# A change to a kernel

A Trainium2 kernel in raw Bass. Each change is traced through the code before it is run; then its result is given, and at the end why.

## The inputs

From the reference program:

~~~python
D_MODEL = 1024
BATCH = 1
SEQ = 1024
DEPTH = 1
DEC_BATCH = 8
DEC_SEQ = 8
PAST_LEN = 4096
PAGE_SIZE = 128
N_META = 16
MLA_HEADS = 8
MLA_Q_RANK = 256
MLA_KV_RANK = 128
MLA_NOPE = 64
MLA_ROPE = 32
MLA_V = 64
MLA_WIDTH = MLA_HEADS * MLA_V
MLA_SCALE = (MLA_NOPE + MLA_ROPE) ** -0.5
ROPE_THETA = 10000.0
Q_BLOCK = 128
HG_HEADS = 4
HG_DK = 128
HG_DV = 128
HG_WIDTH = HG_HEADS * HG_DV
HG_CHUNK = 64
N_EXPERTS = 64
TOP_K = 8
D_EXPERT = 256
D_SHARED = 256
ROUTED_SCALE = 2.5
MOE_BLOCK = 128
NORM_EPS = 1e-6
ALPHA = (2.0 * DEPTH) ** 0.25
BETA = (8.0 * DEPTH) ** -0.25
IN_SPLITS = (MLA_Q_RANK, MLA_KV_RANK, MLA_ROPE, HG_HEADS * HG_DK, HG_HEADS * HG_DK,
             HG_WIDTH, HG_WIDTH, D_MODEL, D_MODEL)
D_IN = MLA_Q_RANK + MLA_KV_RANK + MLA_ROPE + 2 * HG_HEADS * HG_DK + 2 * HG_WIDTH + 2 * D_MODEL
kernel_name = 'hybrid_mla_hgrn2_moe_step'
~~~

The reference program's inputs, by name, type and shape:

~~~text
x_prompt: float32 [1, 1024, 1024]
x_sample: float32 [8, 8, 1024]
cache_mla_ckv: float32 [1, 320, 128, 128]
cache_mla_krope: float32 [1, 320, 128, 32]
state_hgrn: float32 [1, 8, 4, 128, 128]
page_table: int32 [8, 32]
meta_tokens: float32 [16, 1024]
hg_lb_logits: float32 [2, 512]
w_in: float32 [1, 1024, 4512]
q_norm: float32 [1, 256]
kv_norm: float32 [1, 128]
w_uq: float32 [1, 256, 768]
w_uk: float32 [1, 128, 8, 64]
w_uv: float32 [1, 128, 8, 64]
hg_norm: float32 [1, 128]
w_br_mla: float32 [1, 512, 1024]
w_br_hg: float32 [1, 512, 1024]
w_out: float32 [1, 1024, 1024]
ln1_g: float32 [1, 1024]
ln1_b: float32 [1, 1024]
router_w: float32 [1, 1024, 64]
router_bias: float32 [1, 64]
w_exp_gate: float32 [1, 64, 1024, 256]
w_exp_up: float32 [1, 64, 1024, 256]
w_exp_down: float32 [1, 64, 256, 1024]
w_sh_gate: float32 [1, 1024, 256]
w_sh_up: float32 [1, 1024, 256]
w_sh_down: float32 [1, 256, 1024]
ln2_g: float32 [1, 1024]
ln2_b: float32 [1, 1024]
~~~

## The kernel

This version passes the check below. Parts that the changes do not touch are left out, as marked.

~~~python
import concourse.bass as bass
from concourse import mybir
from contextlib import ExitStack
import numpy as np
F32 = mybir.dt.float32
F32R = mybir.dt.float32r
BF16 = mybir.dt.bfloat16
I32 = mybir.dt.int32
ALU = mybir.AluOpType
ACT = mybir.ActivationFunctionType
AX = mybir.AxisListType
DM, SEQ, N_META, SAMPLES, NEW, PAST, PAGE = 1024, 1024, 16, 8, 8, 4096, 128
HEADS, NOPE, ROPE, VDIM, QRANK, CKV = 8, 64, 32, 64, 256, 128
HGH, HGD = 4, 128
EXPERTS, TOPK, DEXP = 64, 8, 256
# ... lines 16 to 20 left out
TP = N_META + SEQ
TS = SAMPLES * NEW
T = TP + TS
NT = -(-T // 128)
LAST = T - 128 * (NT - 1)
TAIL = TP - 128 * (NT - 1)
NCH = 3
CH = T // NCH
KD = DM // 128
C_Q, C_KV, C_KR = 0, QRANK, QRANK + CKV
C_HQ = C_KR + ROPE
C_HF = C_HQ + HGH * HGD
# ... lines 33 to 37 left out
CAP = 160
MAIN, REST = 128, CAP - 128
VCAP = -(-T // CAP) * CAP
KOVER = VCAP // CAP - 1
SLOTS = EXPERTS * VCAP
LAYERS = VCAP // CAP
# ... lines 44 to 46 left out
class Arena:
    def __init__(self, tensor, words):
        self.tensor, self.words, self.at = tensor, words, 0
    def take(self, *shape):
        n = int(np.prod(shape))
        v = self.tensor[:, self.at:self.at + n]
        self.at += n
        assert self.at <= self.words, (self.at, self.words)
        if len(shape) == 2:
            v = v.rearrange("p (a b) -> p a b", a=shape[0])
        if len(shape) == 3:
            v = v.rearrange("p (a b c) -> p a b c", a=shape[0], b=shape[1])
        if len(shape) == 4:
            v = v.rearrange("p (a b c d) -> p a b c d", a=shape[0], b=shape[1], c=shape[2])
        return v
class Steps:
    def __init__(self, eng, sem):
        self.eng, self.sem, self.n = eng, sem, 0
# ... lines 65 to 73 left out
def stage_latents(nc, S, I, O):
    arena, split, PS = S.arena, S.split, S.psum
    HI, LO = 0, 1
    QK, RING = KD // 4, 6
# ... lines 78 to 81 left out
    raw = S.early[:, 0:RING * QK * CH].rearrange("p (r n) -> p r n", r=RING)
# ... lines 83 to 94 left out
    sem = S.sem
    raw_in = [sem(f"l_r{j}") for j in range(RING)]
    w_in, consts, w_small, ones_ready = [sem(f"l_w{j}") for j in range(4)], sem("l_consts"), sem("l_wsmall"), sem("l_ones")
    x_hi, x_lo, w_hi, w_lo = sem("l_xhi"), sem("l_xlo"), sem("l_whi"), sem("l_wlo")
    full, act_free, dve_free = sem("l_full"), sem("l_actf"), sem("l_dvef")
# ... lines 100 to 151 left out
        for dst, src in ((cosT, I["c_cos"]), (sinT, I["c_sin"]),
                         (gq, I["q_norm"][0].rearrange("(j p) -> p j", p=128)),
                         (gkv, I["kv_norm"].rearrange("a p -> p a")),
                         (S.wuk, I["w_uk"][0].rearrange("c h n -> c (h n)")),
                         (S.wuv, I["w_uv"][0].rearrange("c h v -> c (h v)")),
                         (wq.rearrange("p j n -> p (j n)"), I["w_uq"])):
# ... lines 158 to 160 left out
    def _(pe):
# ... lines 162 to 174 left out
        for t, (kind, n, a) in enumerate(order):
# ... lines 176 to 199 left out
            elif kind == "rows":
                pe.wait_ge(c_ready, 9)
                pe.wait_ge(kr_ready, NCH)
                dst, w, first, m, p = row_banks[a]
                src = S.ckvT if w == CKV else S.krT[0:ROPE]
# ... lines 205 to 215 left out
    def _(act):
# ... lines 217 to 229 left out
        for t, (kind, n, a) in enumerate(order):
# ... lines 231 to 256 left out
            elif kind == "rows":
                dst, w, first, m, p = row_banks[a]
# ... lines 259 to 310 left out
def stage_prompt_attention(nc, S, I, O):
    arena, PS, sem = S.arena, S.psum, S.sem
    mark = arena.at
# ... lines 314 to 330 left out
    at, last_in, waits_for, turn = [], [None] * 4, [], 0
# ... lines 332 to 341 left out
    def parts(w):
        return range(2 if UNITS[w][1] >= 4 else 1)
# ... lines 344 to 372 left out
    def _(sp):
# ... lines 374 to 376 left out
        full = 128 * (NT - 1)
        for dst, dsts, src in ((O[2], O[5], S.ckv_rows), (O[3], O[6], S.kr_rows)):
# ... lines 379 to 412 left out
    def _(pe):
# ... lines 414 to 467 left out
        def factors(m):
            name = ("f", m)
            pe.wait_ge(diag_ready, 2 * m + 2)
            await_bank(pe, name)
            for e in range(2):
                ins = pe.matmul(PS[VDIM * e:VDIM * (e + 1), bank(name), 0:128], ones, diag[:, (2 * m + e) % 4], start=True, stop=True)
            ins.then_inc(staged, 1)
# ... lines 475 to 566 left out
    arena.at = mark
def stage_sample_attention(nc, S, I, O):
    arena, PS, sem = S.arena, S.psum, S.sem
    mark = arena.at
# ... lines 571 to 573 left out
    REST = LAST
# ... lines 575 to 668 left out
    def _(pe):
        def turn_keys(k):
            n, hf, s = k // 2, k % 2, (k // 2) % 2
# ... lines 672 to 712 left out
        def values(k):
            n, hf, s = k // 2, k % 2, (k // 2) % 2
# ... lines 715 to 839 left out
    def _(dve):
# ... lines 841 to 853 left out
        take_unit(dve, dve.tensor_copy, ("rest",), pT[0:REST, 3], PS[0:REST, bank(("rest",))])
# ... lines 855 to 860 left out
        def maxima(k):
            for y in range(HB):
                dve.wait_ge(sc_full, HB * k + y + 1)
                dve.tensor_reduce(gmax[:, k % 2, y:y + 1], PS[:, y], AX.X, ALU.max).then_inc(g_maxed, 1)
            dve.wait_ge(g_maxed, HB * (k + 1))
            dve.tensor_reduce(NM[:, k // 2, k % 2:k % 2 + 1], gmax[:, k % 2], AX.X, ALU.max, negate=True).then_inc(maxed, 1)
        def pair_maximum(n):
            dve.wait_ge(maxed, 2 * n + 2)
            dve.wait_ge(rest_maxed, 1)
            dve.tensor_reduce(nM[:, n:n + 1], NM[:, n], AX.X, ALU.min).then_inc(pair_max, 1)
# ... lines 871 to 912 left out
        dve.tensor_copy(S.mlaT[:, :, 128 * (NT - 1):T], PS[:, 0, 0:4 * LAST].rearrange("p (a t) -> p a t", a=4)).then_inc(m_done, 1)
    S.close(block)
    arena.at = mark
def stage_recurrence_inputs(nc, S, I, O):
    arena, split, PS, sem = S.arena, S.split, S.psum, S.sem
    HI, LO = 0, 1
    PRODUCTS = ((HI, HI), (HI, LO), (LO, HI))
    GROUPS = 2 * HGH
    RING = 3
    x = [split.take(KD, T) for _ in (HI, LO)]
    w = split.take(4, 2, KD * 128)
    raw = arena.take(RING, KD * 128)
    sig = arena.take(512)
    logits, lb = arena.take(2, HGH), arena.take(3, HGH)
    raw_in, small_in = [sem(f"h_r{j}") for j in range(RING)], sem("h_small")
    rounded, parted, near_read = sem("h_hi"), sem("h_lo"), sem("h_nr")
# ... lines 929 to 945 left out
    def _(sp):
        for q, (kind, p) in enumerate(pieces):
            if q >= RING:
                sp.wait_ge(parted, q - RING + 1)
            if kind == "x":
                src = I["x_tiles"][p]
            elif p < 8:
                src = I["w_rows"][:, KD * 128 * p:KD * 128 * (p + 1)]
            else:
                src = I["w_cols"][p - 5]
            sp.dma_start(raw[:, q % RING], src).then_inc(raw_in[q % RING], 16)
# ... lines 957 to 960 left out
    def _(pe):
        for g in range(2):
            for i in range(NT):
                u = NT * g + i
                if u >= 4:
                    first = u - 4
                    pe.wait_ge(row_free[first // NT], first % NT + 1)
                if g == 0:
                    pe.wait_ge(parted, number["x", i] + 1)
                for k in range(KD):
                    p = 4 * g + k // 2
                    if i == 0 and k % 2 == 0:
                        pe.wait_ge(parted, number["w", p] + 1)
# ... lines 974 to 980 left out
        for g in range(GROUPS):
            pe.wait_ge(parted, number["w", 8 + g] + 1)
# ... lines 983 to 994 left out
    def _(act):
        def round_piece(*piece):
            kind, p = piece
            q = number[piece]
            act.wait_ge(raw_in[q % RING], 16 * (q // RING + 1))
# ... lines 1000 to 1007 left out
            act.copy(part(piece, HI), loaded(piece)).then_inc(rounded, 1)
# ... lines 1009 to 1031 left out
        for g in range(GROUPS):
            act.wait_ge(group_full, g + 1)
            if g % 2:
                act.activation(col3(S.hf[:, g // 2]), bank3(g), ACT.Sigmoid).then_inc(group_free[1], 1)
            else:
                act.copy(col3(S.hq[:, g // 2]), bank3(g)).then_inc(group_free[0], 1)
# ... lines 1038 to 1040 left out
    def _(dve):
        own = Steps(dve, own_s)
        def part_piece(*piece):
            dve.wait_ge(rounded, number[piece] + 1)
            dve.tensor_tensor(part(piece, LO), loaded(piece), part(piece, HI).bitcast(F32), ALU.subtract).then_inc(parted, 1)
# ... lines 1046 to 1077 left out
def stage_recurrence(nc, S, I, O):
    arena, PS, sem = S.arena, S.psum, S.sem
    mark = arena.at
# ... lines 1081 to 1121 left out
    def _(sp):
# ... lines 1123 to 1127 left out
        sp.dma_start(O[4][0, 0].rearrange("h d v -> d h v"), state).then_inc(state_out, 16)
        sp.dma_start(O[7][0].rearrange("s h d v -> d (s h) v"), samp.rearrange("p s h v -> p (s h) v")).then_inc(state_out, 16)
# ... lines 1130 to 1280 left out
    def _(act):
        def bring(c, n=128):
# ... lines 1283 to 1291 left out
            act.activation(h3(K[:, c % 4], n), S.hf[:, :, cols], ACT.Copy, bias=1.0, scale=-1.0).then_inc(in_ready, 1)
# ... lines 1293 to 1306 left out
        def keep_out(c, n=128):
            act.wait_ge(t_full, c + 1)
            act.copy(S.hq[:, :, 128 * c:128 * c + n], h3(PS[:, 6], n)).then_inc(t_copied, 1)
# ... lines 1310 to 1360 left out
    def _(dve):
        own = Steps(dve, partial)
        def take_level(b, l, full, n=128, only=None):
            dve.wait_ge(lv_full[b], full)
# ... lines 1365 to 1481 left out
    arena.at = mark
def stage_merge(nc, S, I, O):
    arena, split, PS, sem = S.arena, S.split, S.psum, S.sem
    HI, LO = 0, 1
    BR, RING, WR = 4, 3, 3
    J = 2 * KD
    GATE, WORDS = KD * 128, (KD + BR) * 128
# ... lines 1489 to 1491 left out
    raw = arena.take(RING, WORDS)
    sg = arena.take(2, CH)
    raw_in = [sem(f"m_r{j}") for j in range(RING)]
    rounded, parted, rows_hi, rows_lo = sem("m_hi"), sem("m_lo"), sem("m_bhi"), sem("m_blo")
    branch_full, gate_full, sig_ready, gated, unit_done, table_set = (sem("m_" + n) for n in ("bf", "gf", "sig", "gated", "done", "table"))
    S.wout_in = sem("m_wout")
# ... lines 1498 to 1525 left out
    def _(sp):
        for q, piece in enumerate(pieces):
            kind, a = piece
            if q >= RING:
                sp.wait_ge(parted, q - RING + 1)
            if kind == "x":
                n, ks = halves(a)
                src = I["x_cols"][n][:, ks]
            else:
                j, cut = a % J, span(kind)
                src = I["w_merge"][j // 2][:, WORDS * (j % 2) + cut.start:WORDS * (j % 2) + cut.stop]
            sp.dma_start(loaded(piece), src).then_inc(raw_in[q % RING], 16)
            if kind == "w" and a in (8, 12, 16, 20):
                k = 2 * (a // 4 - 2)
                sp.dma_start(S.wout[:, k:k + 2].rearrange("p k n -> p (k n)"), I["w_out"][:, DM * k:DM * (k + 2)]).then_inc(S.wout_in, 16)
            if kind == "w" and a == 24:
                sp.dma_start(S.table, I["c_table"]).then_inc(table_set, 16)
        sp.wait_ge(table_set, 16)
    @block.tensor
    def _(pe):
        def branch(u):
# ... lines 1547 to 1550 left out
            pe.wait_ge(parted, number["w" if u else "wb", u] + 1)
# ... lines 1552 to 1558 left out
        def gate(u):
            n, j = u // J, u % J
            pe.wait_ge(parted, number["w" if u else "wg", u] + 1)
            if u >= 4:
                pe.wait_ge(sig_ready, u - 3)
            for k in range(KD):
                if j == 0 and k % (KD // 2) == 0:
                    pe.wait_ge(parted, number["x", 2 * n + 2 * k // KD] + 1)
# ... lines 1567 to 1586 left out
    def _(act):
        def round_piece(*piece):
            kind, a = piece
            q = number[piece]
            act.wait_ge(raw_in[q % RING], 16 * (q // RING + 1))
# ... lines 1592 to 1596 left out
            act.copy(part(piece, HI), loaded(piece)).then_inc(rounded, 1)
        def round_rows(n, e):
            if n:
                act.wait_ge(branch_full, J * n - 1 + e)
            act.copy(b[:, e, HI], rows_of(n, e)).then_inc(rows_hi, 1)
# ... lines 1602 to 1608 left out
        for u in range(NCH * J):
# ... lines 1610 to 1612 left out
            act.activation(sg[:, u % 2], gate_bank(u), ACT.Sigmoid).then_inc(sig_ready, 1)
# ... lines 1614 to 1622 left out
    def _(dve):
        def part_piece(*piece):
            dve.wait_ge(rounded, number[piece] + 1)
            dve.tensor_tensor(part(piece, LO), loaded(piece), part(piece, HI).bitcast(F32), ALU.subtract).then_inc(parted, 1)
        def part_rows(n, e):
            dve.wait_ge(rows_hi, 2 * n + e + 1)
            dve.tensor_tensor(b[:, e, LO], rows_of(n, e), b[:, e, HI].bitcast(F32), ALU.subtract).then_inc(rows_lo, 1)
        def unit(u):
# ... lines 1631 to 1634 left out
            if j % 2 == 0:
                dve.tensor_tensor(out, sg[:, u % 2], branch_bank(u), ALU.mult).then_inc(gated, 1)
                dve.wait_ge(gated, u + 1)
                dve.tensor_copy(sg[:, u % 2, 0:1], sg[:, u % 2, 0:1]).then_inc(unit_done, 1)
            else:
                dve.tensor_tensor(sg[:, u % 2], sg[:, u % 2], branch_bank(u), ALU.mult).then_inc(gated, 1)
                dve.wait_ge(gated, u + 1)
                dve.tensor_tensor(out, out, sg[:, u % 2], ALU.add).then_inc(unit_done, 1)
# ... lines 1643 to 1669 left out
def stage_route(nc, S, I, O):
    arena, PS, sem = S.arena, S.psum, S.sem
    mark = arena.at
# ... lines 1673 to 1675 left out
    wr = arena.take(KD, EXPERTS)
# ... lines 1677 to 1685 left out
    token = arena.take(NT).bitcast(I32)
    sel_b = arena.take(NT * EXPERTS // 2).bitcast(BF16).rearrange("p (i e) -> p i e", i=NT)
    before, before_b = arena.take(128), arena.take(64).bitcast(BF16)
    ones_b = arena.take(64).bitcast(BF16)
    over = arena.take(KOVER + 1, EXPERTS)
    ob, row0, cols = arena.take(EXPERTS), arena.take(3, EXPERTS), arena.take(8)
    evens = arena.take(32)
    w_in, c_in, bf_ready = sem("o_w"), sem("o_c"), sem("o_bf")
    x_in, x1_out = [sem("o_x0"), sem("o_x1")], sem("o_out")
    mix_full, sum_ready, var_ready, rooted, x1_ready = sem("o_mix"), sem("o_sum"), sem("o_var"), sem("o_root"), sem("o_x1r")
    t_full, t_copied = sem("o_tf"), [sem("o_tc0"), sem("o_tc1")]
    logit_full, score_ready, sel_ready, place_full, entry_ready, scattered = (sem("o_" + n) for n in ("lf", "sr", "sl", "pf", "er", "sc"))
    scattered = [scattered, sem("o_sc1")]
    own_s, count_full, cols_ready, tab_full = sem("o_own"), sem("o_cf"), sem("o_cr"), sem("o_tabf")
    wd, y = wout[:, 0:2], wout[:, 2:5]
# ... lines 1701 to 1707 stand in the diff
        return v.rearrange("p (n c) -> p n c", n=NCH)
    block = S.block()
    @block.sync
    def _(sp):
        sp.dma_start(wr.rearrange("p k n -> p (k n)"), I["router_w"]).then_inc(w_in, 16)
        for dst, name in ((gb[:, 0], "ln1_g"), (gb[:, 1], "ln1_b"), (bias, "router_bias"), (eoff, "c_eoff"), (pid, "c_pid"),
                          (token, "c_token"), (before, "c_before"), (evens[0:1], "c_evens"), (S.blocks_i[0:1, :, 0:EXPERTS], "c_main")):
# ... lines 1715 to 1718 left out
            sp.dma_start(x[0:rows(i), i % 2], I["x_rows"][128 * i:128 * i + rows(i)]).then_inc(x_in[i % 2], 16)
        sp.dma_start(S.w_shared.rearrange("p j k n -> p (j k n)"), I["w_shared"]).then_inc(shared_in, 16)
        for i in range(NT):
            if i == NT - 1:
                sp.wait_ge(mix_full, NT)
# ... lines 1724 to 1729 stand in the diff
        sp.wait_ge(x1_out, 16 * NT)
        for j in range(3):
            sp.wait_ge(y_out[j], 16 * 3)
    @block.gpsimd
    def _(pool):
        for i in range(NT):
            pool.wait_ge(entry_ready, i + 1)
            for k in range(TOPK):
                pool.indirect_dma_start(out=S.table, out_offset=bass.IndirectOffsetOnAxis(ap=slot_i[0:rows(i), i % 2, k:k + 1], axis=0),
# ... lines 1739 to 1744 stand in the diff
            r = rows(i)
            if i >= 2:
                pe.wait_ge(sum_ready, i - 1)
            for c in range(2):
                for k in range(KD):
# ... lines 1750 to 1770 left out
        def places(i):
# ... lines 1772 to 1777 left out
            pe.matmul(PS[0:r, 7, 0:EXPERTS], before_b[0:r, 0:r], sel_b[0:r, i], start=(i == 0), stop=True).then_inc(place_full, 1)
        def shared(g, n):
# ... lines 1780 to 1783 left out
            if n == NCH - 1:
                ins.then_inc(full, 1)
# ... lines 1786 to 1840 left out
    def _(act):
        for i in range(NT + 1):
# ... lines 1843 to 1848 left out
            if i:
# ... lines 1850 to 1853 left out
                act.activation(score[0:r, (i - 1) % 2], PS[0:r, 6, 0:EXPERTS], ACT.Sigmoid).then_inc(score_ready, 1)
        for f in range(2):
            act.wait_ge(full, 2 * f + 1)
            if f:
                act.wait_ge(h_ready, 1)
            act.activation(col3(sg), bank3(0), ACT.Sigmoid).then_inc(sig_ready, 1)
    @block.vector
    def _(dve):
# ... lines 1862 to 1883 left out
        def choose(i):
            r, s = rows(i), i % 2
            dve.wait_ge(score_ready, i + 1)
            if i >= 2:
                dve.wait_ge(scattered[s], 16 * TOPK * (i // 2))
# ... lines 1889 to 1911 left out
        def shared_gate(f):
            dve.wait_ge(sig_ready, f + 1)
            dve.tensor_tensor(col3(sg), col3(sg), bank3(0), ALU.mult).then_inc(gate_free, 1)
        def shared_hidden(f):
            dve.wait_ge(gate_free, f + 1)
            dve.wait_ge(full, 2 * f + 2)
            dve.tensor_tensor(col3(hT[:, f]), col3(sg), bank3(1), ALU.mult).then_inc(h_ready, 1)
# ... lines 1919 to 1944 left out
        dve.tensor_scalar(cols[:, 1:2], cols[:, 6:7], float(EXPERTS * LAYERS), None, ALU.min).then_inc(cols_ready, 1)
        own.link(dve.scalar_tensor_tensor(row0[0:1, 2, 0:32], evens[0:1], ob[0:1, EXPERTS - 1:EXPERTS], one[0:1, 0:32], ALU.is_lt, ALU.mult,
                                          accum_out=cols[0:1, 7:8]))
        own.link(dve.tensor_scalar(cols[0:1, 7:8], cols[0:1, 7:8], float(EXPERTS // 2 - 1), None, ALU.add))
# ... lines 1949 to 1952 left out
        own.link(dve.tensor_copy(S.blocks_i[0:1, :, EXPERTS:2 * EXPERTS], PS[0:1, 7, 0:256].rearrange("p (a b) -> p a b", a=2)[:, :, 0:EXPERTS]))
        shared_hidden(1)
        for i in range(NT):
            r = rows(i)
            dve.wait_ge(row_full, i + 1)
            if i >= 3:
                dve.wait_ge(y_out[i % 3], 16 * (i // 3))
            dve.scalar_tensor_tensor(y[0:r, i % 3], S.x1[0:r, i], ALPHA, PS[0:r, 2 * (i % 4):2 * (i % 4) + 2].rearrange("p b c -> p (b c)"),
# ... lines 1961 to 1989 stand in the diff
    GATE, UP, DOWN = 0, 1, 2
    PRODUCTS = ((HI, HI), (HI, LO), (LO, HI))
    def last_pair(eng):
# ... lines 1993 to 1998 stand in the diff
        return PS[:, XBANK[r]].rearrange("p (k t) -> p k t", k=4)
    def turned_rest():
        return PS[:, EBANK, 256:512].rearrange("p (k t) -> p k t", k=KD)
    def hT():
        return PS[:, HBANK, 0:2 * MAIN].rearrange("p (f t) -> p f t", f=2)
    block = S.block()
    @block.sync
    def _(sp):
        last = last_pair(sp)
        def expert(n):
            return sp.value_load(S.blocks_i[0:1, 0, bass.ds(n, 1)], min_val=0, max_val=EXPERTS - 1)
# ... lines 2010 to 2030 stand in the diff
                n = 2 * it + s
                sp.wait_ge(rest_full, n + 1)
                weights(s, GATE, e[s + 1])
                weights(s, UP, e[s + 1])
                sp.wait_ge(part_copied, 3 * n + 3)
                weights(1 - s, DOWN, e[s])
        final = expert(2 * last + 1)
        sp.wait_ge(part_copied, 6 * last + 3)
        weights(1, DOWN, final)
    @block.gpsimd
    def _(pool):
        last = last_pair(pool)
        before_last = pool.value_load(S.pairs_i[0:1, 1:2], min_val=EXPERTS // 2 - 2, max_val=NBLK_MAX // 2 - 2)
        def layer(n):
            return pool.value_load(S.blocks_i[0:1, 1, bass.ds(n, 1)], min_val=0, max_val=EXPERTS * LAYERS)
        def pick(dst, s, at, sem, count):
            pool.tensor_copy(dst[:, s, 0:2].bitcast(I32), ent_main[:, bass.ds(at, 1)].rearrange("p a w -> p (a w)").bitcast(I32)).then_inc(sem, 1)
            pool.tensor_copy(dst[0:REST, s, 2:4].bitcast(I32), ent_rest[0:REST, bass.ds(at, 1)].rearrange("p a w -> p (a w)").bitcast(I32)).then_inc(sem, 1)
            pool.wait_ge(sem, count)
            pool.sem_inc(passed, 1)
        def gather(s, turn, at):
            n = 2 * turn + s
            pick(gi, s, at, gi_ready, 2 * n + 2)
            for hf, p in enumerate((MAIN, REST)):
                pool.indirect_dma_start(out=xg[0:p, s, hf], out_offset=None, in_=S.x1_dram,
                                        in_offset=bass.IndirectOffsetOnAxis(ap=gi[0:p, s, 2 * hf:2 * hf + 1].bitcast(I32), axis=0),
                                        bounds_check=T - 1, oob_is_err=False).then_inc(xg_in[s], 16)
        def factors(s, turn, at):
            pool.tensor_copy(wi[:, s, 0:1], ent_main[:, bass.ds(at, 1), 1:2].rearrange("p a w -> p (a w)")).then_inc(wi_ready[s], 1)
            pool.tensor_copy(wi[0:2 * REST, s, 1:2], ent_rest[0:2 * REST, bass.ds(at, 1), 1:2].rearrange("p a w -> p (a w)")).then_inc(wi_ready[s], 1)
        def scatter(s, turn, at, first=False):
            n = 2 * turn + s
            if s or not first:
                pool.wait_ge(y_out[1 - s], 32 * (turn + s))
            pool.sem_inc(y_free[1 - s], 1)
            pick(si, s, at, si_ready, 2 * n + 2)
            pool.wait_ge(part_copied, 3 * n + 6)
            pool.sem_inc(passed, 1)
            for hf, p in enumerate((MAIN, REST)):
                pool.indirect_dma_start(out=S.y_dram, in_=y[0:p, s, hf], in_offset=None, compute_op=ALU.add,
                                        out_offset=bass.IndirectOffsetOnAxis(ap=si[0:p, s, 2 * hf:2 * hf + 1].bitcast(I32), axis=0),
                                        bounds_check=T - 1, oob_is_err=False).then_inc(y_out[s], 16)
        def body(it, gathers, ends, first=False):
            at = [layer(2 * it + j) for j in range(2 + (2 if not ends else 0) + (gathers == 2))]
            for s in range(2):
                n = 2 * it + s
                if not ends:
                    pool.wait_ge(h_made, 2 * n + 2)
                    pool.sem_inc(passed, 1)
                    factors(*ahead(s, it, 2), at[s + 2])
                if s < gathers:
                    pool.wait_ge(xr_full, 2 * (n + 2))
                    pool.sem_inc(passed, 1)
# ... lines 2084 to 2099 stand in the diff
        body(before_last, 1, False)
        body(last, 0, True)
        pool.wait_ge(y_out[1], 32 * (last + 1))
    @block.tensor
    def _(pe):
        last = last_pair(pe)
        def turn(s, turn_, r, first=False, before=None):
            n = 2 * turn_ + s
            if r == 0:
                pe.wait_ge(xg_in[s], 32 * (turn_ + 1))
            if not first:
                pe.wait_ge(xr_parted[r], n)
            if before is not None:
                pe.wait_ge(part_copied, 3 * before + 3)
            for j in range(4):
                k = 4 * r + j
                ins = pe.transpose(PS[:, XBANK[r], 128 * j:128 * (j + 1)], xg[:, s, 0, 128 * k:128 * (k + 1)], S.ident)
            ins.then_inc(xr_full, 1)
        def turn_rest(s, turn_):
            for k in range(KD):
# ... lines 2120 to 2139 stand in the diff
                                    wr[:, s, GATE:UP + 1, b, DEXP * k:DEXP * (k + 1)],
                                    start=(k == 0 and j == 0), stop=(k == KD - 1 and j == 2))
            ins.then_inc(main_full, 1)
        def turn_h(s, turn_):
            pe.wait_ge(h_made, 2 * (2 * turn_ + s) + 2)
            for f in range(2):
                pe.transpose(PS[:, HBANK, MAIN * f:MAIN * (f + 1)], h[:, 128 * f:128 * (f + 1)], S.ident)
            pe.transpose(PS[:, HBANK, 2 * MAIN:2 * MAIN + 2 * REST], h_rest[0:2 * REST], S.ident[0:2 * REST, 0:2 * REST]).then_inc(hT_full, 1)
        def down(s, turn_, c):
            n = 2 * turn_ + s
            if c == 0:
                pe.wait_ge(parted[DOWN], n + 1)
                pe.wait_ge(hr_parted, n + 1)
            pe.wait_ge(part_copied, 3 * n + c + 1)
# ... lines 2154 to 2160 stand in the diff
            n = 2 * turn_ + s
            pe.wait_ge(part_copied, 3 * n + 3)
            if following:
                pe.wait_ge(xrest_copied, n + 3)
# ... lines 2165 to 2171 stand in the diff
            for s in range(2):
                one, two = ahead(s, it, 1), ahead(s, it, 2)
                if not (ends and s):
                    gate_up(*one)
                if not ends:
# ... lines 2177 to 2181 left out
                down_rest(s, it, not ends)
                if not (ends and s):
                    turn_h(*one)
        def first_turns(s):
            turn(s, 0, 0, first=(s == 0))
# ... lines 2187 to 2193 stand in the diff
            body(it, False)
        body(last, True)
    @block.scalar
    def _(act):
# ... lines 2198 to 2204 stand in the diff
        def sigmoid_rest(s, turn_):
            act.wait_ge(rest_full, 2 * turn_ + s + 1)
            act.activation(sg_rest[0:2 * REST], PS[0:2 * REST, RBANK, 0:128], ACT.Sigmoid)
            act.copy(up_rest[0:2 * REST], PS[2 * REST:4 * REST, RBANK, 0:128]).then_inc(sig_ready, 1)
        def sigmoid_main(s, turn_):
            act.wait_ge(main_full, 2 * turn_ + s + 1)
            act.activation(sg, PS[:, MBANK, 0:DEXP], ACT.Sigmoid).then_inc(sig_ready, 1)
        def round_h(s, turn_):
            act.wait_ge(hT_full, 2 * turn_ + s + 1)
            act.copy(hr[:, HI], hT()).then_inc(hr_rounded, 1)
        def part(s, turn_, c):
            act.wait_ge(part_full, 3 * (2 * turn_ + s) + c + 1)
            act.copy(y[:, s, 0, 512 * c:512 * (c + 1)], PS[:, DBANK[c]]).then_inc(part_copied, 1)
        def part_rest(s, turn_):
            act.wait_ge(part_full, 3 * (2 * turn_ + s) + 3)
            for q in range(4):
                ins = act.copy(y[0:REST, s, 1, 256 * q:256 * (q + 1)], PS[REST * q:REST * (q + 1), EBANK, 0:256])
            ins.then_inc(part_copied, 1)
        def body(it, ends):
            for s in range(2):
# ... lines 2225 to 2236 left out
                act.wait_ge(y_free[s], it + 1)
# ... lines 2238 to 2243 left out
        for j in range(3):
            act.copy(spare[:, j:j + 1], S.ident[:, 0:1]).then_inc(part_copied, 1)
# ... lines 2246 to 2248 left out
        round_weights(0, 0, UP)
        sigmoid_rest(0, 0)
        round_weights(1, 0, GATE)
        round_weights(1, 0, UP)
        round_weights(0, 0, DOWN)
# ... lines 2254 to 2257 left out
        with act.Fori(0, last) as it:
            body(it, False)
        body(last, True)
    @block.vector
    def _(dve):
# ... lines 2263 to 2269 stand in the diff
        def copy_rest(s, turn_):
            dve.wait_ge(xrest_full, 2 * turn_ + s + 1)
            dve.tensor_copy(x_rest, turned_rest()).then_inc(xrest_copied, 1)
        def hidden_rest(s, turn_):
            n, p = 2 * turn_ + s, 2 * REST
            dve.wait_ge(wi_ready[s], 2 * (turn_ + 1))
            dve.wait_ge(sig_ready, 2 * n + 1)
            dve.tensor_tensor(sg_rest[0:p], sg_rest[0:p], PS[0:p, RBANK, 0:128], ALU.mult).then_inc(gated, 1)
            dve.wait_ge(gated, 2 * n + 1)
            dve.scalar_tensor_tensor(h_rest[0:p], sg_rest[0:p], wi[0:p, s, 1:2], up_rest[0:p], ALU.mult, ALU.mult).then_inc(h_made, 1)
        def hidden_main(s, turn_):
            n = 2 * turn_ + s
            dve.wait_ge(sig_ready, 2 * n + 2)
            dve.tensor_tensor(sg, sg, PS[:, MBANK, 0:DEXP], ALU.mult).then_inc(gated, 1)
            dve.wait_ge(gated, 2 * n + 2)
            dve.scalar_tensor_tensor(h, sg, wi[:, s, 0:1], PS[:, MBANK, DEXP:2 * DEXP], ALU.mult, ALU.mult).then_inc(h_made, 1)
        def part_h(s, turn_):
            dve.wait_ge(hr_rounded, 2 * turn_ + s + 1)
            dve.tensor_copy(hT_rest.rearrange("p f t -> p (f t)"), PS[:, HBANK, 2 * MAIN:2 * MAIN + 2 * REST])
            dve.tensor_tensor(hr[:, LO], hT(), hr[:, HI].bitcast(F32), ALU.subtract).then_inc(hr_parted, 1)
        def body(it, ends):
            for s in range(2):
                one, two = ahead(s, it, 1), ahead(s, it, 2)
                if not ends:
                    part_weights(*two, GATE)
                if not (ends and s):
                    hidden_rest(*one)
                if not ends:
                    part_weights(*two, UP)
                if not (ends and s):
                    hidden_main(*one)
                if not ends:
                    copy_rest(*two)
                    part_half(*two, 0)
                    part_half(*two, 1)
# ... lines 2305 to 2311 stand in the diff
        part_half(0, 0, 1)
        part_weights(0, 0, UP)
        hidden_rest(0, 0)
        part_weights(1, 0, GATE)
        part_weights(1, 0, UP)
        part_weights(0, 0, DOWN)
        hidden_main(0, 0)
        copy_rest(1, 0)
        part_half(1, 0, 0)
        part_half(1, 0, 1)
        part_h(0, 0)
        with dve.Fori(0, last) as it:
# ... lines 2324 to 2330 stand in the diff
    y = arena.take(NT, DM)
    gb = arena.take(2, DM)
    stats, mv = arena.take(NT, 12), arena.take(NT, 4)
    y_in = [sem(f"z_in{i}") for i in range(NT)]
    gb_in, var_ready, rooted, scaled, done, out, own_s = (sem("z_" + n) for n in ("gb", "vr", "rt", "sc", "dn", "out", "own"))
# ... lines 2336 to 2338 left out
    def _(sp):
        for i in range(NT):
            sp.dma_start(y[0:rows(i), i], S.y_dram[128 * i:128 * i + rows(i)]).then_inc(y_in[i], 16)
        for i in range(NT):
# ... lines 2343 to 2346 left out
            if i == 0:
                sp.dma_start(O[0][0, 0:128 - N_META], y[N_META:128, 0]).then_inc(out, 16)
            elif i < NT - 1:
                sp.dma_start(O[0][0, 128 * i - N_META:128 * (i + 1) - N_META], y[:, i]).then_inc(out, 16)
            else:
                sp.dma_start(O[0][0, SEQ - TAIL:SEQ], y[0:TAIL, i]).then_inc(out, 16)
                sp.dma_start(O[1].rearrange("s n d -> (s n) d"), y[TAIL:LAST, i]).then_inc(out, 16)
# ... lines 2354 to 2406 left out
    arena.at = mark
class State:
    def __init__(self, nc, ctx):
        self.nc, self.ctx = nc, ctx
        self.base = Arena(ctx.enter_context(nc.sbuf_tensor("base", [128, BASE], F32)), BASE)
        self.psum = ctx.enter_context(nc.psum_tensor("banks", [128, 8, 512], F32))
        self.parts, self.free = [], ARENA
        ctx.callback(self.shut, 0)
        self.sems = []
# ... lines 2416 to 2421 stand in the diff
        part = ExitStack()
        arena = Arena(part.enter_context(self.nc.sbuf_tensor(name, [128, words], kind)), words)
        self.parts.append((part, words))
        return arena
    def shut(self, n):
        while len(self.parts) > n:
            part, words = self.parts.pop()
            part.close()
            self.free += words
# ... lines 2431 to 2434 left out
    def block(self):
        self.open = self.nc.Block()
        return self.open.__enter__()
    def close(self, block):
# ... lines 2439 to 2445 stand in the diff
        S.ident = S.base.take(128)
        S.ident_b = S.base.take(64).bitcast(BF16)
        S.blocks_i = S.base.take(2, 2 * EXPERTS).bitcast(I32)
        S.pairs_i = S.base.take(2).bitcast(I32)
        mla = S.space("mla", 4 * T).tensor
        S.mlaT = mla[:, :].rearrange("p (a t) -> p a t", a=4)
        S.early = mla[:, :]
        a = S.space("keys", HEADS * VDIM + 2 * T + NT * CKV + 10 * 128)
        S.wuv = a.take(HEADS * VDIM)
        S.ckvT, S.krT = a.take(T), a.take(T)
        S.ckv_rows = a.take(NT, CKV)
        S.qs_c, S.qs_r = a.take(4, 128), a.take(4, 128)
        S.qt_c, S.qt_r = a.take(128), a.take(128)
        a = S.space("queries", HEADS * (T + LAST + NOPE) + NT * ROPE)
        S.qh = a.take(HEADS, T)
        S.qlat = a.take(HEADS, LAST)
        S.wuk = a.take(HEADS * NOPE)
        S.kr_rows = a.take(NT, ROPE)
        S.split = S.space("latents_split", 4 * KD * CH + 6 * KD * 128 + 4 * KD * ROPE, F32R)
        S.arena = S.space("latents_rest")
        stage_latents(nc, S, I, O)
        S.shut(3)
        S.arena = S.space("prompt")
        stage_prompt_attention(nc, S, I, O)
        S.shut(2)
        S.arena = S.space("sample")
# ... lines 2472 to 2474 left out
        hq = S.space("hq", HGH * T).tensor
        S.hq = hq[:, :].rearrange("p (h t) -> p h t", h=HGH)
        hg = S.space("hg", HGH * T + NT * 1024 + 512)
        S.hf = hg.take(HGH, T)
        S.hrows = hg.take(NT, 1024)
        S.gain_b = hg.take(512)
        S.split = S.space("inputs_split", 2 * KD * T + 8 * KD * 128, F32R)
        S.arena = S.space("inputs_rest")
        stage_recurrence_inputs(nc, S, I, O)
        S.shut(3)
        S.arena = S.space("recurrence")
        stage_recurrence(nc, S, I, O)
        S.shut(2)
        S.table = nc.dram_tensor("slot_table", [SLOTS, 2], I32).ap()
        S.x1_dram = nc.dram_tensor("x1_rows", [T, DM], F32).ap()
        S.y_dram = nc.dram_tensor("y_rows", [T, DM], F32).ap()
        mix = S.space("mix", KD * T + KD * DM)
        S.merged = mix.take(KD, T)
        S.wout = mix.take(KD, DM)
        S.split = S.space("merge_split", 2 * KD * CH + 16 * CH + 6 * (KD + 4) * 128, F32R)
        S.arena = S.space("merge_rest")
        stage_merge(nc, S, I, O)
        S.shut(3)
        a = S.arena = S.space("route")
        S.xT = a.take(KD, T)
# ... lines 2500 to 2511 stand in the diff
    pos = np.concatenate([np.arange(TP), PAST + np.arange(TS) % NEW]).astype(np.float32)
    inv = (np.float32(10000.0) ** (-np.arange(half, dtype=np.float32) / np.float32(half))).astype(np.float32)
    ang = (inv[:, None] * pos[None, :]).astype(np.float32)
    cos, sin = np.cos(ang).astype(np.float32), np.sin(ang).astype(np.float32)
# ... lines 2516 to 2518 left out
    smask = np.full((128, 4, LAST), NEG, np.float32)
# ... lines 2520 to 2529 left out
    blocks = (rowblock[:, None] == np.arange(1 + SAMPLES)[None, :]).astype(np.float32)
    table = np.zeros((SLOTS, 2), np.int32)
# ... lines 2532 to 2535 left out
    return {"c_table": table, "c_main": main, "c_token": token, "c_pid": k[:, None].astype(f),
# ... lines 2537 to 2539 left out
            "c_levels": levels, "c_blocks": blocks, "c_eye4": np.tile(np.eye(32, dtype=np.float32), (4, HGH)),
# ... lines 2541 to 2544 left out
OUTS = [(1, SEQ, DM), (SAMPLES, NEW, DM), (1, 1, TP, CKV), (1, 1, TP, ROPE), (1, 1, HGH, HGD, HGD),
        (1, SAMPLES, NEW, CKV), (1, SAMPLES, NEW, ROPE), (1, SAMPLES, HGH, HGD, HGD)]
def kernel(**inputs):
# ... lines 2548 to 2550 left out
    arrays, I = {}, {}
# ... lines 2552 to 2568 left out
    first = [C_Q, C_Q + 128, C_KV] + [c + 128 * h for h in range(HGH) for c in (C_HQ, C_HF)]
# ... lines 2570 to 2578 left out
    parts = [uq[:, :, 0:NOPE], uq[:, :, NOPE:], np.concatenate([uq[:, :, NOPE + h:], uq[:, :, NOPE:NOPE + h]], 2)]
# ... lines 2580 to 2588 left out
        I[name] = nc.dram_tensor(f"in_{name}", a.shape, mybir.dt.from_np(a.dtype), kind="ExternalInput").ap()
    O = [nc.dram_tensor(f"out_{i}", s, F32, kind="ExternalOutput").ap() for i, s in enumerate(OUTS)]
# ... lines 2591 to 2593 left out
~~~

## The check

Each version is built for the chip and then run in the instruction-level simulator with its race detector on. The run must end, and the outputs must be finite and agree with the reference within bounds. A version can fail by a data race, a semaphore race, a deadlock, NaN or inf, wrong values, a read of memory that it has not written, or a refusal by the build. The simulator fills memory that was never written with NaN and refuses most reads of bytes that still belong to an earlier tile.

## Change 1, to the kernel above

~~~diff
--- before.py
+++ after.py
@@ -1701,7 +1701,7 @@
     hT, sg = S.merged[:, 0:2], S.merged[:, 2]
     wd_in, full, gate_free = sem("d_wd"), sem("d_full"), sem("d_free")
     sig_ready, h_ready, row_full, y_ready = (sem("d_" + n) for n in ("sg", "hr", "rf", "yr"))
-    y_out = [sem(f"d_yo{j}") for j in range(3)]
+    y_out, xg_zero, X = [sem(f"d_yo{j}") for j in range(3)], sem("d_xz"), S.X
     def bank3(g):
         return PS[:, 3 * (g % 2):3 * (g % 2) + NCH, 0:CH]
     def col3(v):
@@ -1724,6 +1724,18 @@
                 sp.dma_start(wd.rearrange("p k n -> p (k n)"), I["w_sh_down"]).then_inc(wd_in, 16)
             sp.wait_ge(x1_ready, i + 1)
             sp.dma_start(S.x1_dram[128 * i:128 * i + rows(i)], S.x1[0:rows(i), i]).then_inc(x1_out, 16)
+        for n, j, name in ((0, 0, "w_exp_gate"), (0, 1, "w_exp_up"), (1, 0, "w_exp_gate"), (1, 1, "w_exp_up"), (0, 2, "w_exp_down")):
+            sp.dma_start(X.raw[n][j], I[name][n]).then_inc(X.raw_in[j][n], 16)
+        slots = S.table.rearrange("(b r e) w -> r b (e w)", b=LAYERS, r=CAP)
+        def layers(v):
+            return v[:, 0:EXPERTS * LAYERS].rearrange("p (b e) w -> p b (e w)", b=LAYERS).bitcast(I32)
+        sp.dma_start(X.ent_main[:, EXPERTS * LAYERS].bitcast(I32), I["c_table"][0:128]).then_inc(X.ent_in, 16)
+        sp.dma_start(X.ent_rest[0:2 * REST, EXPERTS * LAYERS].bitcast(I32), I["c_table"][0:2 * REST]).then_inc(X.ent_in, 16)
+        for s in range(2):
+            sp.wait_ge(scattered[s], 16 * TOPK * ((NT + 1 - s) // 2))
+        sp.dma_start(layers(X.ent_main), slots[0:MAIN]).then_inc(X.ent_in, 16)
+        for j in range(2):
+            sp.dma_start(layers(X.ent_rest)[REST * j:REST * (j + 1)], slots[MAIN:CAP]).then_inc(X.ent_in, 16)
         for i in range(NT):
             sp.wait_ge(y_ready, i + 1)
             sp.dma_start(S.y_dram[128 * i:128 * i + rows(i)], y[0:rows(i), i % 3]).then_inc(y_out[i % 3], 16)
@@ -1739,6 +1751,22 @@
                                         in_=entry[0:rows(i), i % 2, k].bitcast(I32), in_offset=None).then_inc(scattered[i % 2], 16)
         pool.wait_ge(scattered[0], 16 * TOPK * ((NT + 1) // 2))
         pool.wait_ge(scattered[1], 16 * TOPK * (NT // 2))
+        pool.wait_ge(x1_out, 16 * NT)
+        pool.wait_ge(full, 4)
+        for n in range(2):
+            pool.memset(X.xg[:, n].rearrange("p b c -> p (b c)"), 0.0).then_inc(xg_zero, 1)
+        pool.wait_ge(X.ent_in, 16 * 5)
+        pool.wait_ge(xg_zero, 2)
+        for n in range(2):
+            pool.tensor_copy(X.gi[:, n, 0:2].bitcast(I32), X.ent_main[:, n].bitcast(I32)).then_inc(X.gi_ready, 1)
+            pool.tensor_copy(X.gi[0:REST, n, 2:4].bitcast(I32), X.ent_rest[0:REST, n].bitcast(I32)).then_inc(X.gi_ready, 1)
+            pool.wait_ge(X.gi_ready, 2 * n + 2)
+            for hf, p in enumerate((MAIN, REST)):
+                pool.indirect_dma_start(out=X.xg[0:p, n, hf], out_offset=None, in_=S.x1_dram,
+                                        in_offset=bass.IndirectOffsetOnAxis(ap=X.gi[0:p, n, 2 * hf:2 * hf + 1].bitcast(I32), axis=0),
+                                        bounds_check=T - 1, oob_is_err=False).then_inc(X.xg_in[n], 16)
+            pool.tensor_copy(X.wi[:, n, 0:1], X.ent_main[:, n, 1:2]).then_inc(X.wi_ready[n], 1)
+            pool.tensor_copy(X.wi[0:2 * REST, n, 1:2], X.ent_rest[0:2 * REST, n, 1:2]).then_inc(X.wi_ready[n], 1)
     @block.tensor
     def _(pe):
         def mix(i):
@@ -1961,29 +1989,49 @@
                                      ALU.mult, ALU.add).then_inc(y_ready, 1)
     S.close(block)
     arena.at = mark
+class ExpertBuffers:
+    def __init__(self, S, mla, hq, mix):
+        def blocks(v, n):
+            return [v[:, 2 * DM * j:2 * DM * (j + 1)] for j in range(n)]
+        T2, FREE = 3 * T, KD * T
+        entries = (EXPERTS * LAYERS + 1) * 2
+        g0, u0 = blocks(mla, 2)
+        g1, u1 = blocks(mix[:, T2:], 2)
+        d1 = mix[:, 0:2 * DM]
+        self.small = Arena(mix[:, 2 * DM:T2], T2 - 2 * DM)
+        at = T2 + 4 * DM
+        self.ent_main = mix[:, at:at + entries].rearrange("p (n w) -> p n w", w=2)
+        self.picks = Arena(mix[:, at + entries:FREE], FREE - at - entries)
+        self.y = mix[:, FREE:FREE + 4 * DM].rearrange("p (s h n) -> p s h n", s=2, h=2)
+        at = FREE + 5 * DM
+        d0 = mix[:, at:at + 2 * DM]
+        self.ent_rest = mix[:, at + 2 * DM:at + 2 * DM + entries].rearrange("p (n w) -> p n w", w=2)
+        self.x_rest = mix[:, FREE + 4 * DM:FREE + 4 * DM + KD * REST].rearrange("p (k t) -> p k t", k=KD)
+        self.raw = [[g0, u0, d0], [g1, u1, d1]]
+        self.xg = hq[:, 0:4 * DM].rearrange("p (s h n) -> p s h n", s=2, h=2)
+        self.gi, self.wi, self.si = self.picks.take(2, 4), self.picks.take(2, 2), self.picks.take(2, 4)
+        self.raw_in = [[S.keep(f"e_{n}{s}") for s in range(2)] for n in ("wg", "wu", "wd")]
+        self.xg_in, self.wi_ready = ([S.keep(f"e_{n}{s}") for s in range(2)] for n in ("xg", "wi"))
+        self.ent_in, self.gi_ready = S.keep("e_en"), S.keep("e_gi")
 def stage_experts(nc, S, I, O):
-    arena, split, PS, sem = S.arena, S.split, S.psum, S.sem
-    mark = arena.at
-    raw = arena.take(2, 3, 2 * DM)
-    xg = arena.take(2, 2, DM)
-    y = arena.take(2, 2, DM)
-    sg, h = arena.take(DEXP), arena.take(DEXP)
-    sg_rest, up_rest, h_rest = (arena.take(128) for _ in range(3))
-    x_rest, hT_rest = arena.take(KD, REST), arena.take(2, REST)
-    ent_main, ent_rest = (arena.take(EXPERTS * LAYERS + 1, 2) for _ in range(2))
-    gi, wi, si = arena.take(2, 4), arena.take(2, 2), arena.take(2, 4)
-    spare = arena.take(8)
-    wr = split.take(2, 3, 2, 2 * DM)
+    split, PS, sem, X = S.split, S.psum, S.sem, S.X
+    raw, xg, y, x_rest, ent_main, ent_rest, gi, wi, si = X.raw, X.xg, X.y, X.x_rest, X.ent_main, X.ent_rest, X.gi, X.wi, X.si
+    sg, h = X.small.take(DEXP), X.small.take(DEXP)
+    sg_rest, up_rest, h_rest = (X.small.take(128) for _ in range(3))
+    hT_rest = X.small.take(2, REST)
+    spare = X.picks.take(8)
+    wr = split.take(2, 2, 2, 2 * DM)
+    wdr = split.take(2, 2 * DM)
     xr = split.take(2, KD, MAIN)
     hr = split.take(2, 2, MAIN)
-    raw_in = [[sem(f"e_{n}{s}") for s in range(2)] for n in ("wg", "wu", "wd")]
-    xg_in, y_out, y_free, wi_ready = ([sem(f"e_{n}{s}") for s in range(2)] for n in ("xg", "yo", "yf", "wi"))
-    ent_in, gi_ready, si_ready, passed = sem("e_en"), sem("e_gi"), sem("e_si"), sem("e_ps")
+    raw_in, xg_in, wi_ready, gi_ready = X.raw_in, X.xg_in, X.wi_ready, X.gi_ready
+    y_out, y_free = ([sem(f"e_{n}{s}") for s in range(2)] for n in ("yo", "yf"))
+    si_ready, passed = sem("e_si"), sem("e_ps")
     rounded, parted = ([sem(f"e_{n}{j}") for j in range(3)] for n in ("hi", "lo"))
     xr_full, xr_rounded, xr_parted = sem("e_xrf"), sem("e_xrh"), [sem("e_xrl0"), sem("e_xrl1")]
     main_full, rest_full, sig_ready, gated, h_made = (sem("e_" + n) for n in ("gm", "gr", "sg", "gg", "hm"))
     hT_full, hr_rounded, hr_parted = sem("e_ht"), sem("e_hrh"), sem("e_hrl")
-    part_full, part_copied, xg_zero = sem("e_pf"), sem("e_pc"), sem("e_xz")
+    part_full, part_copied = sem("e_pf"), sem("e_pc")
     xrest_full, xrest_copied = sem("e_xef"), sem("e_xec")
     XBANK, MBANK, RBANK, DBANK, EBANK, HBANK = (0, 1), 2, 3, (4, 5), 6, 7
     HI, LO = 0, 1
@@ -1993,6 +2041,8 @@
         return eng.value_load(S.pairs_i[0:1, 0:1], min_val=EXPERTS // 2 - 1, max_val=NBLK_MAX // 2 - 1)
     def ahead(s, it, j):
         return (s + j) % 2, it + (s + j) // 2
+    def parts(s, j):
+        return wdr if j == DOWN else wr[:, s, j]
     def half(v, r):
         return v[:, 4 * r:4 * r + 4]
     def turned(r):
@@ -2010,21 +2060,7 @@
         def weights(s, j, e):
             name = ("w_exp_gate", "w_exp_up", "w_exp_down")[j]
             src = I[name][bass.ds(e, 1)].rearrange("a p n -> p (a n)")
-            sp.dma_start(raw[:, s, j], src).then_inc(raw_in[j][s], 16)
-        slots = S.table.rearrange("(b r e) w -> r b (e w)", b=LAYERS, r=CAP)
-        def layers(v):
-            return v[:, 0:EXPERTS * LAYERS].rearrange("p (b e) w -> p b (e w)", b=LAYERS).bitcast(I32)
-        sp.dma_start(layers(ent_main), slots[0:MAIN]).then_inc(ent_in, 16)
-        for j in range(2):
-            sp.dma_start(layers(ent_rest)[REST * j:REST * (j + 1)], slots[MAIN:CAP]).then_inc(ent_in, 16)
-        sp.dma_start(ent_main[:, EXPERTS * LAYERS].bitcast(I32), I["c_table"][0:128]).then_inc(ent_in, 16)
-        sp.dma_start(ent_rest[0:2 * REST, EXPERTS * LAYERS].bitcast(I32), I["c_table"][0:2 * REST]).then_inc(ent_in, 16)
-        weights(0, GATE, 0)
-        weights(0, UP, 0)
-        sp.wait_ge(xg_in[0], 32)
-        weights(1, GATE, 1)
-        weights(1, UP, 1)
-        weights(0, DOWN, 0)
+            sp.dma_start(raw[s][j], src).then_inc(raw_in[j][s], 16)
         with sp.Fori(0, last) as it:
             e = [expert(2 * it + 1 + s) for s in range(3)]
             for s in range(2):
@@ -2084,16 +2120,9 @@
                     gather(*ahead(s, it, 3), at[s + 3])
                 scatter(s, it, at[s], first)
         pool.sem_inc(y_free[0], 1)
-        pool.memset(xg[:, 1].rearrange("p b c -> p (b c)"), 0.0).then_inc(xg_zero, 1)
-        starts = [layer(j) for j in range(3)]
-        pool.wait_ge(ent_in, 16 * 5)
-        pool.wait_ge(xg_zero, 2)
-        gather(0, 0, starts[0])
-        factors(0, 0, starts[0])
-        gather(1, 0, starts[1])
-        factors(1, 0, starts[1])
+        third = layer(2)
         pool.wait_ge(xr_full, 2)
-        gather(0, 1, starts[2])
+        gather(0, 1, third)
         body(0, 2, False, first=True)
         with pool.Fori(1, before_last) as it:
             body(it, 2, False)
@@ -2120,20 +2149,26 @@
                 ins = pe.transpose(PS[:, EBANK, 256 + REST * k:256 + REST * (k + 1)], xg[0:REST, s, 1, 128 * k:128 * (k + 1)],
                                    S.ident[0:REST, 0:REST])
             ins.then_inc(xrest_full, 1)
-        def gate_up(s, turn_):
+        def gate_up(s, turn_, first=False):
             n = 2 * turn_ + s
             pe.wait_ge(xrest_copied, n + 1)
             for j in (GATE, UP):
-                pe.wait_ge(parted[j], n + 1)
+                if first:
+                    pe.wait_ge(raw_in[j][s], 16)
+                else:
+                    pe.wait_ge(parted[j], n + 1)
             for k in range(KD):
                 for w in (GATE, UP):
                     for f in range(2):
                         q, at = REST * (2 * w + f), DEXP * k + 128 * f
-                        ins = pe.matmul(PS[q:q + REST, RBANK, 0:128], x_rest[:, k], raw[:, s, w, at:at + 128],
+                        ins = pe.matmul(PS[q:q + REST, RBANK, 0:128], x_rest[:, k], raw[s][w][:, at:at + 128],
                                         start=(k == 0), stop=(k == KD - 1), skip_group_check=True)
             ins.then_inc(rest_full, 1)
             for r in range(2):
                 pe.wait_ge(xr_parted[r], n + 1)
+            if first:
+                for j in (GATE, UP):
+                    pe.wait_ge(parted[j], 1)
             for k in range(KD):
                 for j, (a, b) in enumerate(PRODUCTS):
                     ins = pe.matmul(PS[:, MBANK].rearrange("p (j n) -> p j n", j=2), xr[:, a, k],
@@ -2154,7 +2189,7 @@
             for f in range(2):
                 at = DM * f + 512 * c
                 for j, (a, b) in enumerate(PRODUCTS):
-                    ins = pe.matmul(PS[:, DBANK[c]], hr[:, a, f], wr[:, s, DOWN, b, at:at + 512],
+                    ins = pe.matmul(PS[:, DBANK[c]], hr[:, a, f], wdr[:, b, at:at + 512],
                                     start=(f == 0 and j == 0), stop=(f == 1 and j == 2))
             ins.then_inc(part_full, 1)
         def down_rest(s, turn_, following):
@@ -2165,7 +2200,7 @@
             for f in range(2):
                 for q in range(4):
                     at = DM * f + 256 * q
-                    ins = pe.matmul(PS[REST * q:REST * (q + 1), EBANK, 0:256], hT_rest[:, f], raw[:, s, DOWN, at:at + 256],
+                    ins = pe.matmul(PS[REST * q:REST * (q + 1), EBANK, 0:256], hT_rest[:, f], raw[s][DOWN][:, at:at + 256],
                                     start=(f == 0), stop=(f == 1), skip_group_check=True)
             ins.then_inc(part_full, 1)
         def body(it, ends):
@@ -2187,7 +2222,7 @@
             turn_rest(s, 0)
             turn(s, 0, 1, first=(s == 0))
         first_turns(0)
-        gate_up(0, 0)
+        gate_up(0, 0, first=True)
         first_turns(1)
         turn_h(0, 0)
         with pe.Fori(0, last) as it:
@@ -2198,7 +2233,7 @@
         last = last_pair(act)
         def round_weights(s, turn_, j):
             act.wait_ge(raw_in[j][s], 16 * (turn_ + 1))
-            act.copy(wr[:, s, j, HI], raw[:, s, j]).then_inc(rounded[j], 1)
+            act.copy(parts(s, j)[:, HI], raw[s][j]).then_inc(rounded[j], 1)
         def round_half(s, turn_, r):
             act.wait_ge(xr_full, 2 * (2 * turn_ + s) + r + 1)
             act.copy(half(xr[:, HI], r), turned(r)).then_inc(xr_rounded, 1)
@@ -2263,7 +2298,7 @@
         last = last_pair(dve)
         def part_weights(s, turn_, j):
             dve.wait_ge(rounded[j], 2 * turn_ + s + 1)
-            dve.tensor_tensor(wr[:, s, j, LO], raw[:, s, j], wr[:, s, j, HI].bitcast(F32), ALU.subtract).then_inc(parted[j], 1)
+            dve.tensor_tensor(parts(s, j)[:, LO], raw[s][j], parts(s, j)[:, HI].bitcast(F32), ALU.subtract).then_inc(parted[j], 1)
         def part_half(s, turn_, r):
             dve.wait_ge(xr_rounded, 2 * (2 * turn_ + s) + r + 1)
             dve.tensor_tensor(half(xr[:, LO], r), turned(r), half(xr[:, HI], r).bitcast(F32), ALU.subtract).then_inc(xr_parted[r], 1)
@@ -2305,7 +2340,6 @@
                 if not (ends and s):
                     part_weights(*one, DOWN)
                     part_h(*one)
-        dve.memset(xg[:, 0].rearrange("p b c -> p (b c)"), 0.0).then_inc(xg_zero, 1)
         part_weights(0, 0, GATE)
         copy_rest(0, 0)
         part_half(0, 0, 0)
@@ -2324,7 +2358,6 @@
             body(it, False)
         body(last, True)
     S.close(block)
-    arena.at = mark
 def stage_out(nc, S, I, O):
     arena, PS, sem = S.arena, S.psum, S.sem
     mark = arena.at
@@ -2416,6 +2449,8 @@
     def sem(self, name):
         self.sems.append(self.nc.alloc_semaphore(name))
         return self.sems[-1]
+    def keep(self, name):
+        return self.nc.alloc_semaphore(name)
     def space(self, name, words=None, kind=F32):
         words = self.free if words is None else words
         self.free -= words
@@ -2439,7 +2474,7 @@
         self.open.__exit__(None, None, None)
 BASE = 128 + 64 + 4 * EXPERTS + 8
 ARENA = 53200 - BASE
-SPLIT = 2 * 3 * 2 * 2 * DM + 2 * KD * MAIN + 4 * MAIN
+SPLIT = 5 * 2 * 2 * DM + 2 * KD * MAIN + 4 * MAIN
 def build(nc, I, O):
     with ExitStack() as ctx:
         S = State(nc, ctx)
@@ -2500,12 +2535,14 @@
         S.x1 = a.take(NT, DM)
         S.x_pair, S.gain_bias = (mla[:, 2 * DM * j:2 * DM * (j + 1)].rearrange("p (a n) -> p a n", a=2) for j in range(2))
         S.w_shared = hq[:, 0:2 * KD * DEXP].rearrange("p (j k n) -> p j k n", j=2, k=KD)
+        S.X = ExpertBuffers(S, mla, hq, mix.tensor)
         stage_route(nc, S, I, O)
         S.recycle()
+        S.shut(3)
+        S.split = S.space("split", SPLIT, F32R)
+        stage_experts(nc, S, I, O)
         S.shut(0)
-        S.split = S.space("split", SPLIT, F32R)
-        S.arena = S.space("rest")
-        stage_experts(nc, S, I, O)
+        S.arena = S.space("out")
         stage_out(nc, S, I, O)
 def constants():
     half = ROPE // 2
~~~

### Trace

1. Hunks in order.
 - Route names: `y_out` kept, `xg_zero`, `X` added.
 - Route SP: five expert weight loads, two dummy-entry loads, the `scattered` waits, three table loads on `X.ent_in`.
 - Route Pool: waits on `x1_out` and `full`, memsets of `X.xg`, picks, gathers and factors for blocks 0 and 1.
 - `ExpertBuffers`: raw weights, `xg`, `y`, entries and small tiles placed in `mla`, `hq`, `mix`.
 - `stage_experts`: names rebound, down weights rounded into one `wdr`, `parts` helper added.
 - SP prologue removed. Pool prologue cut to `third` and one gather.
 - PE: `gate_up(..., first)` waits on `raw_in` in place of `parted` for the rest product; `down` reads `wdr`; `down_rest` reads `raw[s][DOWN]`.
 - ACT and DVE address through `parts`; the DVE memset of `xg` is dropped.
 - `keep`, `SPLIT`, and the order of `shut` and `space` in `build`.

2. Layout. T = 1040 + 64 = 1104, NT = 9, LAYERS = 7, entries = 449·2 = 898, T2 = 3312, FREE = 8832, and `mix` has 17024 words. In it: d1 0..2048, small 2048..3312, g1 3312..5360, u1 5360..7408, ent_main 7408..8306, picks 8306..8832, y 8832..12928, x_rest 12928..13184, d0 13952..16000, ent_rest 16000..16898. Small takes 256+256+384+64 = 960 of 1264. Picks takes 28 of 526. `mla` and `hq` have 4416 words each for 4096 used. Nothing overlaps and all of it fits.

3. Do the early loads overwrite live route data? Route uses `S.merged[:, 0:3]`, words 0..3312, and `wout[:, 0:5]`, words 8832..13952. The loads go to 3312..8306 and 13952..16898. The mix products read all of `merged` and `wout`, but SP has passed `sp.wait_ge(mix_full, NT)`. g0 and u0 cover `x_pair` and `gain_bias`. SP has also passed `sp.wait_ge(x1_ready, i + 1)` for i = 8. The normalisation lines are left out, so whether `x1_ready` sits on the last reader of `gb` cannot be read directly; the printed lines give no contrary use.

4. Is `w_shared` still read when `xg` is zeroed? Both are `hq[:, 0:4096]`. There are four shared groups, each with `ins.then_inc(full, 1)` at n = NCH-1, and ACT and DVE wait for up to `full` 4. The Trainium skill's TensorE page states that MATMULs complete in program order, so `pool.wait_ge(full, 4)` covers every reader.

5. Early gathers. `X.ent_in` receives 2 + 1 + 2 = 5 DMAs and the wait is for 80. SP waits `scattered[0]` at 128·5 and `scattered[1]` at 128·4 before reading the table, matching nine tiles. `x1_out` at 144 precedes the reads of `x1_dram`. `gi_ready` waits 2 and 4; experts continues with n = 2 at 6. `xg_in` is 32 per slot, and `wi_ready` 2 per slot. The kept semaphores are outside `self.sems`, so their counts carry over if the unseen `recycle` goes by that list.

6. Space. Parts before the split are `mla`, `hq`, `mix`: 4416+4416+17024 = 25856 words. ARENA = 53200−456 = 52744, leaving 26888. SPLIT = 20480+2048+512 = 23040. It fits, and the takes 16384+4096+2048+512 match. `S.shut(0)` precedes the space for `out`.

7. One `wdr` for both slots: can rounding unit n+1 overwrite it while unit n multiplies? SP loads the raw DOWN of n+1 after `part_copied` 3n+3, which means unit n−1 is copied (three spare copies come first). That does not order it after unit n's `down`. Protection would come from ACT placing the rounding behind `part(s, it, 1)`, which waits `part_full` 3n+2. The ACT body lines are left out. DVE's LO write follows `rounded[DOWN]`, so it inherits ACT's position. This point stays open and the verdict does not rest on it.

8. The replaced wait in `gate_up`. Before, PE waited `parted[GATE]` and `parted[UP]` ≥ 1 ahead of the rest product. Its increment of `rest_full` therefore told SP two things: PE had read the raw weights, and ACT and DVE had finished their rounding reads. Now the first call waits only `pe.wait_ge(xrest_copied, 1)` and `pe.wait_ge(raw_in[j][s], 16)`, and the `parted` wait stands after `ins.then_inc(rest_full, 1)`.

9. Who uses `rest_full` = 1? SP, at it = 0, s = 0: `sp.wait_ge(rest_full, n + 1)`, then `weights(s, GATE, e[s + 1])` and `weights(s, UP, e[s + 1])`. These DMAs write `raw[0][GATE]` and `raw[0][UP]` with the data of block 2. Nothing else in the SP stream holds them: the removed prologue leaves only value loads ahead of the loop.

10. Is GATE closed? DVE runs `part_weights(0, 0, GATE)` and then `copy_rest(0, 0)`, whose increment is `xrest_copied`. DVE is a strict FIFO, and the Trainium skill's VectorE page says the next op does not start until the pipe empties. A looser reading of a Vector instruction that is not held would still not matter, since UP is the clearer case. GATE's reads of `raw` come ahead of the copy that PE waits for, and ACT's read precedes them through `rounded[GATE]`.

11. Is UP closed? DVE's order is `copy_rest(0, 0)`, `part_half(0, 0, 0)`, `part_half(0, 0, 1)`, `part_weights(0, 0, UP)`. PE's rest product needs only `copy_rest` and the two raw loads. ACT's `round_weights(0, 0, UP)` reads `raw[0][1]`, and nothing makes `copy_rest` wait for it: `copy_rest` waits only `xrest_full` 1. DVE's subtraction reads `raw[0][1]` still later. The chain to the overwrite is `copy_rest` → `xrest_copied` 1 → rest product → `rest_full` 1 → SP → DMA into `raw[0][1]`. No link passes through `rounded[UP]` or `parted[UP]`.

12. Could PE's later wait help? `for j in (GATE, UP): pe.wait_ge(parted[j], 1)` guards only the main product and comes after the increment. For s = 1, `gate_up(1, 0)` uses the default `first=False` and waits `parted` ≥ 2 before `rest_full` 2, so that slot is ordered. On a typical schedule the 32 fp32 rest matmuls may take longer than the rounding, so values could come out right; the accesses are unordered all the same.

13. Remaining places. The DOWN load for slot 1 at it = 0 goes to d1, `mix[:, 0:2048]`, whose route readers ended with that block. The zeroing of both `xg` halves is waited with `xg_zero` 2 before the gathers. The Pool gather into `xg[0]` for turn 1 keeps its `xr_full` 2 wait.

14. Forecast: the certain fault is the missing order between SP's block-2 load into `raw[0][UP]` and the prologue reads of the same bytes by ACT and DVE. It exists in the dependency graph on every schedule and is met at the first loop trip. The open `wdr` point would also be a data race and comes later. A race detector that follows semaphore order should report a data race.

Verdict before the run: it fails with a data race (chance of passing: 8 in 100).

### Result

The version failed with a data race.

~~~text
RaceCondition: Single-core race (core 0)
WRITE(mla) without proper synchronization with prior op READ(mla) which is DVE instruction #1430, but this WRITE is only synchronized with DVE instructions through #1427. The current op is SDMA packets on HWDGE queue of SP (qSPDynamicHW) engines 0,1,2,3,4,5,6,7,8,9,10,11,12,13,14,15 (#171 on engine 0).
Prior Instruction I-15252 : DVE TensorTensor wait:S[e_hi1]>=1 out=[dt.float32r@split_set+6144:[[23040, 128], [1, 2048]]] in=[dt.float32@mla_set+2048:[[4416, 128], [1, 2048]], dt.float32@split_set+4096:[[23040, 128], [1, 2048]]] op=AluOpType.subtract  update:S[e_lo1]++1
Current Instruction I-13606 :  SP DMACopy out=[dt.float32@mla_set+2048:[[4416, 128], [1, 2048]], R64[SP_bcreg0_lo:SP_bcreg0_hi]] in=[dt.float32@in_w_exp_up_set:R[SP_tmp_13603][[2048, 128], [1, 2048]], R64[SP_bcreg0_lo:SP_bcreg0_hi]] queue=qSPDynamicHW mode=Copy oob_is_err=True cce_op=AluOpType.bypass single_packet=False ant_dge_precooked=True  update:S[e_wu0]+=16
~~~

## Trying a fix

Steps 8, 9 and 11 found this fault. The SP copy from `w_exp_up` into `mla+2048` is the block-2 load of `raw[0][UP]`. DVE #1430, with its `e_lo1` increment, is `part_weights(0, 0, UP)`; the write is ordered only through DVE #1427.

~~~diff
--- before.py
+++ after.py
@@ -2062,4 +2062,6 @@
             src = I[name][bass.ds(e, 1)].rearrange("a p n -> p (a n)")
             sp.dma_start(raw[s][j], src).then_inc(raw_in[j][s], 16)
+        for j in (GATE, UP):
+            sp.wait_ge(parted[j], 1)
         with sp.Fori(0, last) as it:
             e = [expert(2 * it + 1 + s) for s in range(3)]
~~~

Count 1 of `parted[UP]` follows the DVE read and, through `rounded[UP]`, the ACT read, so both precede SP's first overwrite; `rest_full` still covers PE. Later slots wait for `parted` inside `gate_up`. The prologue needs no load from the loop, so no waiting cycle arises, and the early rest product stays. Later `parted` increments follow on DVE. The main risk is a race on the shared `wdr`, whose ACT order rests on left-out lines and likely places rounding after `part`. Chance of passing: 80 in 100.

The patched version passed the check.

The run confirms that the two waits together close the reported race, which the code ties to `parted[UP]`, and that no other fault fails the check; the patched version was not run on a chip. It cures the fault and keeps the early rest product. SP gives up issuing block 2's loads before both low parts. No run tested either wait alone. The forecast's ACT order for `wdr` was a guess at left-out lines; the pass shows no race there.

## Why change 1 failed

The deciding rule comes from the code: a semaphore orders only what its increment follows. `rest_full` used to stand for the rounding reads as well, because `pe.wait_ge(parted[j], n + 1)` came ahead of the rest product. With `first=True` it proves of DVE's work only what goes up to the copy that raises `xrest_copied` to 1. A chip could be harmed too (not run): here no wait or drain orders SP's load behind DVE's read, so block 2's weights may replace the words before the low part is formed.

The trace in hindsight. Steps 8, 9 and 11 decided it and hold. Two statements are loose. Step 4: "ACT and DVE wait for up to `full` 4"; in the printed lines ACT waits only for 3, DVE for 4, and Pool's wait closes the point anyway. Step 14: "The open `wdr` point would also be a data race"; the patched version keeps those lines and shows none. Step 10 rests on the pipe emptying and passes off as "a looser reading" what the same page states outright, that an instruction that is not held starts earlier; the message's order through DVE's copy likely settles GATE. Steps 3, 5 and 7 rested partly on left-out lines (the `gb` readers, `recycle`, the ACT body); the patched version clears all three for the checker.

To carry over. When a consumer's wait moves behind its own increment or is swapped for an earlier event, list every waiter on that increment and ask which readers of the reused buffer it used to cover.
